# A change to a kernel

A Trainium2 kernel in raw Bass. Each change is traced through the code before it is run; then its result is given, and at the end why.

## The inputs

From the reference program:

~~~python
D_MODEL = 1024
BATCH = 1
SEQ = 256
DEPTH = 1
CHUNK = 64
CONV_WIDTH = 512
CONV_GROUPS = 8
CONV_TAPS = 3
N_HEADS = 8
HEAD_DIM = 64
ATTN_WIDTH = N_HEADS * HEAD_DIM
D_FF = 4 * D_MODEL
Q_BLOCK = 128
N_MOD = 6
EPS = 1e-6
IN_COLS = 3 * CONV_WIDTH + 3 * ATTN_WIDTH + 2 * D_MODEL
CONV_CH = 256
CONV_WIDTH_2 = 31
N_Q_HEADS = 12
N_KV_HEADS = 4
Q_PER_KV = N_Q_HEADS // N_KV_HEADS
NSA_WIDTH = N_Q_HEADS * HEAD_DIM
MIX_WIDTH = CONV_CH + NSA_WIDTH
KV_WIDTH = N_KV_HEADS * HEAD_DIM
CMP_LEN = 32
CMP_STRIDE = 16
CMP_HIDDEN = 256
SEL_BLOCK = 64
SEL_TOPK = 8
WINDOW = 512
Q_BLOCK_2 = 64
N_BRANCH = 3
FORCED_BONUS = 1000.0
D_FF_2 = -(-8 * D_MODEL // (3 * 256)) * 256
IN_COLS_2 = 2 * CONV_CH + NSA_WIDTH + 6 * KV_WIDTH + N_BRANCH * N_Q_HEADS
_drawn_inputs = setup_inputs
def setup_inputs(seed=0):
    out = dict(first_inputs(seed))
    for name, value in second_inputs(seed + 1).items():
        if name != "x":
            out[name + "_2"] = value
    return out
def setup_inputs(seed=0):
    import zlib
    import numpy as np
    out = dict(_drawn_inputs(seed))
    spreads = {}
    factors = {'b_ada': 3.136,
     'conv_b_2': 8.0,
     'conv_ln_g_2': 3.736,
     'conv_ln_b_2': 26.869,
     'cmp_k_pe_2': 48.864,
     'cmp_v_pe_2': 3.433}
    for name, (base, spread) in spreads.items():
        noise = np.random.default_rng([zlib.crc32(name.encode()), seed]).standard_normal(out[name].shape)
        drawn = base * np.exp(spread * noise) if base else spread * noise
        out[name] = jnp.asarray(drawn.astype(out[name].dtype))
    for name, factor in factors.items():
        out[name] = (out[name] * factor).astype(out[name].dtype)
    return out
~~~

## The kernel

This version passes the check below. Parts that the changes do not touch are left out, as marked.

~~~python
import math
import numpy as np
import concourse.bass as bass
from concourse import mybir
ALU = mybir.AluOpType
ACT = mybir.ActivationFunctionType
AX = mybir.AxisListType
F32 = mybir.dt.float32
F32R = mybir.dt.float32r
I32 = mybir.dt.int32
P = 128
CHUNK_COLS = 256
CHUNK_TILES = 8
N_RAW = 4
N_SPLIT = 3
# ... lines 16 to 28 left out
class Queues:
    def __init__(self, semaphores):
        self.sem = semaphores
# ... lines 32 to 34 left out
    def put(self, engine, issue, waits=(), signal=True):
        for sem, value in flat(waits):
# ... lines 37 to 43 left out
        sem = self.sem[engine]
        self.items[engine].append(lambda e: issue(e).then_inc(sem, 1))
        return (sem, self.count[engine])
    def load(self, engine, out, in_, sem, total, waits=()):
        self.put(engine, lambda e: e.dma_start(out, in_).then_inc(sem, 16), waits, signal=False)
        return (sem, total)
    def matmul(self, out, stationary, moving, start, stop, waits=(), signal=False):
        return self.put("pe", lambda e: e.matmul(out, stationary, moving, start=start, stop=stop,
                                                 skip_group_check=True), waits, signal)
    def transpose(self, out, in_, identity, waits=(), signal=False):
        return self.put("pe", lambda e: e.transpose(out, in_, identity), waits, signal)
    def act(self, out, in_, func, waits=(), scale=1.0, bias=None, accum=None):
        if bias is None:
            if accum is None:
                return self.put("act", lambda e: e.activation(out, in_, func, scale=scale), waits)
            return self.put("act", lambda e: e.activation(out, in_, func, scale=scale,
                                                          accum_out=accum), waits)
        if accum is None:
            return self.put("act", lambda e: e.activation(out, in_, func, scale=scale, bias=bias), waits)
        return self.put("act", lambda e: e.activation(out, in_, func, scale=scale, bias=bias,
                                                      accum_out=accum), waits)
    def tt(self, out, a, b, op, waits=(), engine="dve"):
        return self.put(engine, lambda e: e.tensor_tensor(out, a, b, op), waits)
    def ts(self, out, a, s1, op1, s2=None, op2=None, waits=(), engine="dve"):
        if op2 is None:
            return self.put(engine, lambda e: e.tensor_scalar(out, a, s1, None, op1), waits)
        return self.put(engine, lambda e: e.tensor_scalar(out, a, s1, s2, op1, op2), waits)
    def stt(self, out, a, s, b, op1, op2, waits=()):
        return self.put("dve", lambda e: e.scalar_tensor_tensor(out=out, in0=a, scalar=s, in1=b,
                                                                op0=op1, op1=op2), waits)
    def copy(self, out, in_, waits=(), engine="dve"):
        return self.put(engine, lambda e: e.tensor_copy(out, in_), waits)
    def recip(self, out, in_, waits=()):
        return self.put("dve", lambda e: e.reciprocal(out, in_), waits)
    def reduce(self, out, in_, op, waits=(), negate=False):
        return self.put("dve", lambda e: e.tensor_reduce(out, in_, AX.X, op, negate=negate), waits)
    def scan(self, out, a, b, initial, op1, op2, waits=()):
        return self.put("dve", lambda e: e.tensor_tensor_scan(out, a, b, initial, op1, op2), waits)
    def memset(self, out, value, waits=(), engine="dve"):
        return self.put(engine, lambda e: e.memset(out, value), waits)
def flat(waits):
    if waits is None:
# ... lines 86 to 91 left out
        self.hi, self.lo = hi, lo
        self.ready = [None] * tiles
class WeightStream:
    def __init__(self, q, raw, raw_sem, hi, lo):
        self.q, self.raw, self.raw_sem, self.hi, self.lo = q, raw, raw_sem, hi, lo
# ... lines 97 to 99 left out
        self.landed, self.raw_free, self.parts, self.split_free = [], [], [], []
    def add(self, source, split=True, use=None):
        rows, cols = source.shape
        assert rows % P == 0 and rows // P * cols <= CHUNK_TILES * CHUNK_COLS
        self.plan.append((source, use or split))
    def raw_view(self, n):
# ... lines 106 to 112 stand in the diff
                waits = self.raw_free[n - N_RAW] if n >= N_RAW else None
                source = self.plan[n][0].rearrange("(k p) c -> p k c", p=P)
                self.landed.append(self.q.load("sp", self.raw_view(n), source, self.raw_sem[n % N_RAW],
                                               16 * (n // N_RAW + 1), waits))
                self.raw_free.append(None)
# ... lines 118 to 123 stand in the diff
                    self.raw_free[n] = split(self.raw_view(n), self.landed[n])
                    if self.raw_free[n] is None:
                        return
                    self.parts.append(None)
                elif split:
                    slot = self.n_split % N_SPLIT
                    free = self.split_free[self.n_split - N_SPLIT] if self.n_split >= N_SPLIT else None
                    if self.n_split >= N_SPLIT and free is None:
                        return
                    kt, cols = source.shape[0] // P, source.shape[1]
                    hi = self.hi[slot][:, 0:kt * cols]
                    lo = self.lo[slot][:, 0:kt * cols]
                    raw = self.raw[n % N_RAW][:, 0:kt * cols]
                    t_hi = self.q.act(hi, raw, ACT.Copy, [self.landed[n], free])
                    t_lo = self.q.tt(lo, raw, hi.bitcast(F32), ALU.subtract, [t_hi, self.landed[n], free])
                    self.raw_free[n] = t_lo
                    shape = "p (k c) -> p k c"
                    self.parts.append((hi.rearrange(shape, k=kt), lo.rearrange(shape, k=kt),
                                       t_hi, t_lo, self.n_split))
                    self.n_split += 1
                    self.split_free.append(None)
                else:
                    self.parts.append(None)
                self.split += 1
                continue
            return
    def products(self, n):
        return sum(not callable(use) for _, use in self.plan[self.used:n])
    def next(self):
        self.ahead()
        while callable(self.plan[self.used][1]):
            self.used += 1
        self.used += 1
        return self.used - 1
    def done(self, n, ticket):
        if self.parts[n] is None:
            self.raw_free[n] = ticket
        else:
            self.split_free[self.parts[n][4]] = ticket
def build(nc, a, out):
    T, D = a["x"].shape[1], a["x"].shape[2]
    TT = T // P
    DT = D // P
# ... lines 167 to 169 left out
    HD = 64
# ... lines 171 to 173 left out
    CH2 = a["conv_b_2"].shape[1]
    TAPS2 = a["conv_w_2"].shape[1]
    KV = 4
    KVW = KV * HD
    QH = (a["w_out_2"].shape[1] - CH2) // HD
    PER_KV = QH // KV
    FF2 = a["w_down_2"].shape[1]
    CMP_LEN, CMP_HID = a["cmp_k_w1_2"].shape[1], a["cmp_k_w1_2"].shape[3]
    STRIDE = CMP_LEN // 2
    N_CHUNKS = T // STRIDE
    N_CMP = N_CHUNKS - 1
    assert T // 64 <= 8 and T <= 512
    INV_SQRT = HD ** -0.5
# ... lines 187 to 189 left out
    with fixed:
        def sem(name):
            return fixed.enter_context(nc.semaphore(name))
        def alloc(stack, name, shape, dt=F32):
            return stack.enter_context(nc.sbuf_tensor(name, shape, dt))
        q = Queues({name: sem("done_" + name) for name in ("sp", "pe", "act", "dve", "pool")})
        bank = [fixed.enter_context(nc.psum_tensor(f"bank{i}", [P, 512], F32)) for i in range(8)]
        bank_readers = [None] * 8
        SUMS = 3
# ... lines 199 to 201 left out
        stream = WeightStream(q, raw, [sem(f"raw_landed{i}") for i in range(N_RAW)], w_hi, w_lo)
        x_T = alloc(fixed, "x_T", [P, DT, T])
        act_hi = alloc(fixed, "act_hi", [P, DT, T], F32R)
        act_lo = alloc(fixed, "act_lo", [P, DT, T], F32R)
        wide = [alloc(fixed, f"wide{i}", [P, DT, T]) for i in range(3)]
        rms = alloc(fixed, "rms", [P, T])
        rstd = alloc(fixed, "rstd", [P, T])
        ident = alloc(fixed, "ident", [P, P])
# ... lines 210 to 212 left out
        rows = {0: [], 1: []}
# ... lines 214 to 229 left out
        row_tile = [alloc(fixed, f"row_tile{i}", [P, P]) for i in range(2)]
        col_tile = [alloc(fixed, f"col_tile{i}", [P, P]) for i in range(2)]
        def cols(name, first, n):
            part, at = row_at[name]
            return col_tile[part][:, at + first:at + first + n]
        mod_acc = [alloc(fixed, f"mod_acc{i}", [P, D]) for i in range(2)]
        mod = alloc(fixed, "mod", [P, 6 * DT])
        scale1 = alloc(fixed, "scale1", [P, DT])
        scale2 = alloc(fixed, "scale2", [P, DT])
        gain1 = alloc(fixed, "gain1", [P, DT])
        gain2 = alloc(fixed, "gain2", [P, DT])
# ... lines 241 to 253 left out
        at = 0
# ... lines 255 to 259 left out
        ADA_TILES = CHUNK_TILES * CHUNK_COLS // D
        ADA_CHUNKS = DT // ADA_TILES
# ... lines 262 to 282 left out
        SHIFT1, SCALE1, GATE1, SHIFT2, SCALE2, GATE2 = range(6)
# ... lines 284 to 308 left out
        at = 0
# ... lines 310 to 313 left out
        in2_order = ("cu", "cv", "q0", "ks", "g", "kw", "vs", "vw", "q1", "kc", "w1k0", "w1k1", "q2",
                     "vc", "w1v0", "w1v1")
        FIRST_HEAD_AFTER = in2_order.index("kw")
# ... lines 317 to 328 left out
        for s in columns("w_out_2", 0, D):
            stream.add(s)
        for c in range(0, FF2, CHUNK_COLS):
            for base in (0, FF2):
                for s in columns("w_gate_up_2", base + c, CHUNK_COLS):
# ... lines 334 to 348 stand in the diff
        ident_ready = q.put("pool", lambda e: e.affine_select(
            out=ident[:], in_=ident[:], compare_op=ALU.not_equal, fill=1.0, base=0,
            pattern=[[-1, P]], channel_multiplier=1), t)
        ones_ready = q.memset(ones[:], 1.0)
# ... lines 353 to 363 left out
                out=m, in_=m, compare_op=ALU.is_gt, fill=0.0, base=0,
                pattern=[[1, P]], channel_multiplier=-1), t)
        main_ring = [0, 1, 2]
        ring_pos = [0]
# ... lines 368 to 395 stand in the diff
                t = q.matmul(bank[b][:, k:k + 1], acc[:, k * P:(k + 1) * P], ones[:, 0:1], True, True,
                             [mod_chunk[v], ones_ready, bank_readers[b]], signal=(k == DT - 1))
            mod_acc_readers[v % 2], mod_acc_busy[v % 2] = t, False
            bank_readers[b] = q.tt(mod[:, v * DT:(v + 1) * DT], bank[b][:, 0:DT], cols("b_ada", v * DT, DT),
                                   ALU.add, [t, cols_ready])
            mod_vector[v] = bank_readers[b]
            return bank_readers[b]
# ... lines 403 to 409 left out
        def split_tiles(act, k, n, source, ready, free=None):
            t_hi = q.act(act.hi[:, k:k + n, :], source, ACT.Copy, [ready, free])
            t_lo = q.tt(act.lo[:, k:k + n, :], source, act.hi[:, k:k + n, :].bitcast(F32),
                        ALU.subtract, [t_hi, ready, free])
            for i in range(k, k + n):
                act.ready[i] = [t_hi, t_lo]
            return [t_hi, t_lo]
        squares = wide[2]
        pending_sums = []
        sums_done = [None]
# ... lines 420 to 435 stand in the diff
                      scale=1.0 / width, bias=eps[:, 0:1])
            bank_readers[SUMS] = t
            return q.recip(rstd[:], rms[:], [t, free])
        def preload(func):
# ... lines 440 to 464 stand in the diff
                for tt_ in range(TT):
# ... lines 466 to 481 stand in the diff
            v_nat = alloc(phase, "v_nat", [P, TT, ATTN])
            c_gate = alloc(phase, "c_gate", [P, CT, T])
            b_gate = alloc(phase, "b_gate", [P, CT, T])
            padded = alloc(phase, "padded", [P, CT, T + 2])
# ... lines 486 to 502 left out
            def stick_scores(h):
# ... lines 504 to 507 left out
                free = head.get(h - 2)
                t1 = q.act(beta[h % 2][:], bank[b][:, 0:3 * P], ACT.Sigmoid, [t, free], scale=INV_SQRT)
                t2 = q.act(nbeta[h % 2][:], bank[b][:, 0:3 * P], ACT.Sigmoid, [t, free], scale=-INV_SQRT)
# ... lines 511 to 592 left out
            for i in range(DT // 2):
                b = next_bank()
                t = product(b, mixed)
                s2 = slice(2 * i, 2 * i + 2)
# ... lines 597 to 600 left out
            for i in range(DT // 2):
                b = next_bank()
                t = product(b, heads_o)
                s2 = slice(2 * i, 2 * i + 2)
# ... lines 605 to 608 left out
                merged_ready = split_tiles(act, 2 * i, 2, gates[1][:, s2, :], t, act_free[0])
                between()
            t = q.ts(scale2[:], mod[:, SCALE2 * DT:(SCALE2 + 1) * DT], 1.0, ALU.add, waits=mod_vector[SCALE2])
            t2 = q.tt(scale2[:], scale2[:], cols("g_pre_mlp", 0, DT), ALU.mult, t)
# ... lines 613 to 647 stand in the diff
            hidden = Split(alloc(phase, "hidden_hi", [P, FT, T], F32R), alloc(phase, "hidden_lo", [P, FT, T], F32R), FT)
# ... lines 649 to 656 stand in the diff
                t = q.tt(r, r, r, ALU.mult, t)
                relu_free[i % 4] = split_tiles(hidden, 2 * i, 2, r, t)
# ... lines 659 to 674 stand in the diff
            q2 = alloc(phase, "q2", [HD, QH, T])
            keys = {n: alloc(phase, n + "_T", [HD, KV, T]) for n in ("ks", "kw")}
            vals = {n: alloc(phase, n + "_nat", [P, TT, KVW]) for n in ("vs", "vw")}
            gate = alloc(phase, "gate", [P, TT, 3 * QH])
            bias = alloc(phase, "bias", [P, QH, 3 * P])
# ... lines 680 to 691 left out
            C_ROWS = C_HEADS * N_CMP
# ... lines 693 to 697 left out
            free = mlp_done
            conv_u = wide[0][:, 0:CT2, :]
            conv_s = wide[0][:, CT2:2 * CT2, :]
# ... lines 701 to 707 left out
            N_WINDOWS = (KV + 1) * N_CHUNKS - 1
# ... lines 709 to 725 left out
            dist_c_ready = q.ts(dist_c[:], dist_ci[:], -0.5 * (CMP_LEN - 1), ALU.add, waits=[t, free])
# ... lines 727 to 741 left out
            cmp_zeros = q.memset(cmp_in[:, :, KV, :], 0.0, free, engine="pool")
            pad2_ready = q.memset(conv_pad[:, :, 0:PAD], 0.0, act.ready[DT - 1], engine="pool")
            ready = {}
            conv_done = [None] * CT2
# ... lines 746 to 752 stand in the diff
                    if eng == "dve":
                        t = q.stt(conv_acc[:, j, :], conv_pad[:, j, k:k + T], tap, conv_acc[:, j, :],
                                  ALU.mult, ALU.add, t)
                    else:
                        tmp = conv_tmp[:, k % 2, :]
                        tm = q.ts(tmp, conv_pad[:, j, k:k + T], tap, ALU.mult, waits=t if k > 2 else None, engine=eng)
# ... lines 759 to 767 left out
            def pair_tokens(name):
                waits = [ready[name], cmp_zeros, ready.get("cmp_in_free")]
                out_ = []
                for g in range(KV):
                    src = cmp_raw[g % 2 * HD:(g % 2 + 1) * HD, g // 2, :].rearrange(
                        "p (c l two) -> p two l c", two=2, l=STRIDE // 2)
                    for par in range(2):
                        o = cmp_in[par * HD:(par + 1) * HD, :, g, :]
                        if par:
                            out_.append(q.act(o, src[:, par], ACT.Copy, waits))
                        else:
# ... lines 779 to 785 stand in the diff
                src = stream.raw_view(c)
                dst = bank[SUMS][0:N_WINDOWS, 0:CMP_HID]
                for j in range(CHUNK_TILES):
                    first = half == 0 and j == 0
                    flat_in = cmp_in[:, j].rearrange("p g c -> p (g c)")
                    t = q.matmul(dst, flat_in[:, half:half + N_WINDOWS], src[:, j, :], first,
                                 half == 1 and j == CHUNK_TILES - 1,
                                 [stream.landed[c], ready["cmp_in"], bank_readers[SUMS] if first else None],
                                 signal=(j == CHUNK_TILES - 1))
# ... lines 795 to 799 left out
            def cmp_hidden():
# ... lines 801 to 805 left out
                src = bank[b][:, 0:2 * P].rearrange("p (m g c) -> p m g c", m=2, c=N_CHUNKS)
# ... lines 807 to 818 left out
            def cmp_values():
# ... lines 820 to 829 left out
                for h in range(QH):
                    g, i = h // PER_KV, h % C_HEADS
                    t2 = q.ts(vc_own[:, h, :], bank[b][0:C_ROWS, g * HD:(g + 1) * HD], own_rows[:, i:i + 1],
                              ALU.mult, waits=[t, own_ready])
                ready["vc"] = bank_readers[b] = t2
            def cmp_scores():
# ... lines 836 to 851 left out
                t = q.ts(stat_c[:], stat_c[:], MASK_LIMIT, ALU.max, waits=t)
# ... lines 853 to 855 left out
                t = q.ts(stat_c[:], stat_c[:], 1e-30, ALU.max, waits=t)
# ... lines 857 to 871 left out
            def conv_norm_begin():
# ... lines 873 to 875 left out
                t = bank_readers[SUMS] = q.ts(mean, bank[SUMS][:, 0:T], 1.0 / CH2, ALU.mult,
                                              waits=[t, ready["vc_nat_free"]])
                for j in range(CT2):
                    t2 = q.tt(conv_acc[:, j, :], conv_acc[:, j, :], mean, ALU.subtract, [t, conv_done[j]])
# ... lines 880 to 886 stand in the diff
                    t = q.tt(z, z, rstd[:], ALU.mult, [rstd_ready, ready["centred"]])
                    t = q.ts(z, z, cols("conv_ln_g_2", j, 1), ALU.mult, cols("conv_ln_b_2", j, 1), ALU.add, waits=t)
                    t = q.act(z, z, ACT.Silu, t)
                    split_tiles(act, j, 1, conv_acc[:, j:j + 1, :], t, act_free[0])
# ... lines 891 to 901 left out
            def softmax(h):
                g, par = h // PER_KV, h % N_HEADS_IN_FLIGHT
                ts_ = []
                for br, (kn, _) in enumerate(BR):
# ... lines 906 to 911 left out
                    for i, (lo_, hi_) in enumerate(((0, P), (P, 3 * P))):
                        c = 2 * br + i
                        t2 = q.reduce(neg_max[par][:, c:c + 1], sc[:, lo_:hi_], ALU.max,
# ... lines 915 to 918 left out
            def normalise(h):
                par = h % N_HEADS_IN_FLIGHT
                tot = total[par]
                t = q.ts(tot[:], tot[:], 1e-30, ALU.max, waits=exps[h])
# ... lines 923 to 926 left out
                for br in range(2):
                    for i, (lo_, hi_) in enumerate(((0, P), (P, 3 * P))):
                        c = 2 * br + i
                        sc = score[2 * par + br]
                        out_.append(q.ts(sc[:, lo_:hi_], sc[:, lo_:hi_], tot[:, c:c + 1], ALU.mult, waits=t,
# ... lines 932 to 946 left out
            def attend(h, probs_T_ready):
                g, par, base = h // PER_KV, h % 2, h % 2 * HD
                o = bank[O2_BANK][base:base + HD, :]
                for br, (_, vn) in enumerate(BR):
# ... lines 951 to 953 left out
                    t = q.matmul(o[:, P:T], v[:, 1, g * HD:(g + 1) * HD], p_T[:, 2 * P:3 * P], False, br == 1,
                                 signal=True)
# ... lines 956 to 960 left out
            def head_step(h):
                if 2 <= h <= QH + 1:
                    probs_T[h - 2] = turn(h - 2, probs[h - 2])
                if h < QH:
                    softmax(h)
                if 1 <= h <= QH:
# ... lines 967 to 1007 stand in the diff
            def background(engine, n):
                while n and work[engine]:
                    try:
                        next(work[engine][0])
                        n -= 1
# ... lines 1013 to 1024 stand in the diff
            for h in range(QH + 3):
                head_step(h)
                background("dve", 3)
# ... lines 1028 to 1033 left out
            for i in range(QH // 2):
                b = next_bank()
                for h in (2 * i, 2 * i + 1):
                    base = h % 2 * HD
                    t = q.matmul(bank[b][base:base + HD, 0:T], vc_own[:, h, :], pc_T[:, h // C_HEADS, :], True, True,
                                 [ready["vc"], ready["pc_T"], bank_readers[b]], signal=True)
                t = bank_readers[b] = q.tt(heads_o2[i], heads_o2[i], bank[b][:, 0:T], ALU.add, [t, ready["o", i]])
# ... lines 1041 to 1046 stand in the diff
            s2 = slice(2 * i, 2 * i + 2)
# ... lines 1048 to 1079 stand in the diff
        out_v = out_nat[:].rearrange("p k t -> p (k t)").rearrange("p (t d) -> p t d", t=TT)
        fin = []
        for k in range(DT):
            fin.append(q.stt(normed[:, k, :], x_T[:, k, :], cols("final_norm", k, 1), rstd[:], ALU.mult, ALU.mult,
                             [rstd_ready, x_ready[k]]))
        n_stores = 0
        for tt_ in range(TT):
            for k in range(0, DT, 4):
# ... lines 1088 to 1097 left out
                q.load("sp", out[0, tt_ * P:(tt_ + 1) * P, k * P:(k + 4) * P], out_v[:, tt_, k * P:(k + 4) * P],
                       out_sem, 16 * n_stores, t)
        q.put("sp", lambda e: e.wait_ge(out_sem, 16 * n_stores), signal=False)
# ... lines 1101 to 1103 left out
        def _(e):
# ... lines 1105 to 1141 left out
~~~

## The check

Each version is built for the chip and then run in the instruction-level simulator with its race detector on. The run must end, and the outputs must be finite and agree with the reference within bounds. A version can fail by a data race, a semaphore race, a deadlock, NaN or inf, wrong values, a read of memory that it has not written, or a refusal by the build. The simulator fills memory that was never written with NaN and refuses most reads of bytes that still belong to an earlier tile.

## Change 1, to the kernel above

~~~diff
--- before.py
+++ after.py
@@ -106,7 +106,7 @@
         source, _ = self.plan[n]
         kt, cols = source.shape[0] // P, source.shape[1]
         return self.raw[n % N_RAW][:, 0:kt * cols].rearrange("p (k c) -> p k c", k=kt)
-    def ahead(self):
+    def ahead(self, limit=None):
         while True:
             n = self.loaded
             if n < len(self.plan) and (n < N_RAW or self.raw_free[n - N_RAW] is not None):
@@ -118,6 +118,8 @@
                 self.loaded += 1
                 continue
             n = self.split
+            if limit is not None and n >= limit:
+                return
             if n < self.loaded and self.products(n) < N_SPLIT:
                 source, split = self.plan[n]
                 if callable(split):
@@ -334,15 +336,18 @@
                     stream.add(s)
         for s in columns("w_down_2", 0, D):
             stream.add(s)
-        rows_sem, x_sem, w2_sem, out_sem = sem("rows_landed"), sem("x_landed"), sem("w2_landed"), sem("stored")
+        rows_sem = [sem("rows0_landed"), sem("rows1_landed")]
+        x_sem, w2_sem, out_sem = sem("x_landed"), sem("w2_landed"), sem("stored")
         x_nat = wide[0]
         x_nat_v = x_nat[:].rearrange("p k t -> p (k t)").rearrange("p (t d) -> p t d", t=TT)
-        n_rows = sum(len(r) for r in rows.values())
+        def load_rows(part):
+            n = len(rows[part])
+            for at, source in rows[part]:
+                ticket = q.load("act", row_tile[part][at:at + source.shape[0], :], source, rows_sem[part], 16 * n)
+            return ticket
+        rows_landed = [load_rows(0)]
         x_landed = q.load("act", x_nat_v, a["x"][0].rearrange("(t p) d -> p t d", p=P), x_sem, 16)
-        for part in (0, 1):
-            for at, source in rows[part]:
-                rows_landed = q.load("act", row_tile[part][at:at + source.shape[0], :], source,
-                                     rows_sem, 16 * n_rows)
+        rows_landed.append(load_rows(1))
         for dst, name in ((w2k, "cmp_k_w2_2"), (w2v, "cmp_v_w2_2")):
             w2_landed = q.load("act", dst[:], w(name).rearrange("(m p) d -> p m d", p=P), w2_sem, 32)
         t = q.memset(ident[:], 0.0, engine="pool")
@@ -368,28 +373,40 @@
         def next_bank():
             ring_pos[0] += 1
             return main_ring[ring_pos[0] % len(main_ring)]
+        def passes(n, b, act, k, start, stop, tokens_first=False, k0=0):
+            hi, lo, t_hi, t_lo, _ = stream.parts[n]
+            kt, n_cols = hi.shape[1], hi.shape[2]
+            first, ticket = start and k == 0, None
+            last_m = (TT if tokens_first else n_cols // P) - 1
+            for m in range(last_m + 1):
+                for wp, ap, t_w in ((hi, act.hi, t_hi), (hi, act.lo, t_hi), (lo, act.hi, t_lo)):
+                    if tokens_first:
+                        dst = bank[b][:, m * n_cols:(m + 1) * n_cols]
+                        lhs, rhs = ap[:, k0 + k, m * P:(m + 1) * P], wp[:, k, :]
+                    else:
+                        dst = bank[b][:, m * T:(m + 1) * T]
+                        lhs, rhs = wp[:, k, m * P:(m + 1) * P], ap[:, k0 + k, :]
+                    ticket = q.matmul(dst, lhs, rhs, first, stop and k == kt - 1 and wp is lo,
+                                      [t_w, act.ready[k0 + k], bank_readers[b] if first else None],
+                                      signal=(k == kt - 1 and m == last_m and wp is lo))
+                    first = False
+            return ticket
         def product(b, act, k0=0, start=True, stop=True, tokens_first=False):
             n = stream.next()
-            hi, lo, t_hi, t_lo, _ = stream.parts[n]
-            kt, n_cols = hi.shape[1], hi.shape[2]
-            first = start
-            for k in range(kt):
-                last_m = (TT if tokens_first else n_cols // P) - 1
-                for m in range(last_m + 1):
-                    for wp, ap, t_w in ((hi, act.hi, t_hi), (hi, act.lo, t_hi), (lo, act.hi, t_lo)):
-                        if tokens_first:
-                            dst = bank[b][:, m * n_cols:(m + 1) * n_cols]
-                            lhs, rhs = ap[:, k0 + k, m * P:(m + 1) * P], wp[:, k, :]
-                        else:
-                            dst = bank[b][:, m * T:(m + 1) * T]
-                            lhs, rhs = wp[:, k, m * P:(m + 1) * P], ap[:, k0 + k, :]
-                        ticket = q.matmul(dst, lhs, rhs, first, stop and k == kt - 1 and wp is lo,
-                                          [t_w, act.ready[k0 + k], bank_readers[b] if first else None],
-                                          signal=(k == kt - 1 and m == last_m and wp is lo))
-                        first = False
+            for k in range(stream.parts[n][0].shape[1]):
+                ticket = passes(n, b, act, k, start, stop, tokens_first, k0)
             stream.done(n, ticket)
             flush_sums()
             return ticket
+        def two_products(b0, b1, act):
+            n0, n1 = stream.next(), stream.next()
+            for k in range(DT):
+                t0 = passes(n0, b0, act, k, True, True)
+                t1 = passes(n1, b1, act, k, True, True)
+            stream.done(n0, t0)
+            stream.done(n1, t1)
+            flush_sums()
+            return [t0, t1]
         def modulation_sum(v):
             b, acc = next_bank(), mod_acc[v % 2]
             for k in range(DT):
@@ -420,16 +437,17 @@
         def flush_sums():
             while pending_sums:
                 pending_sums.pop(0)()
-        def norm_begin(k, n, source, ready, free=None, last=DT - 1, pair_add=True):
-            t = q.act(squares[:, k:k + n, :], source, ACT.Square, [ready, free])
-            if n == 2 and pair_add:
-                t = q.tt(squares[:, k, :], squares[:, k, :], squares[:, k + 1, :], ALU.add, t)
-            def sum_(t=t):
+        def norm_begin(k, n, source, ready, free=None, last=DT - 1, pair_add=None):
+            t_squares = t = q.act(squares[:, k:k + n, :], source, ACT.Square, [ready, free])
+            if pair_add:
+                t = q.tt(squares[:, k, :], squares[:, k, :], squares[:, k + 1, :], ALU.add, t, engine=pair_add)
+            def sum_():
                 for i in range(k, k + (1 if pair_add else n)):
-                    final = i == last or (n == 2 and pair_add and k + 1 == last)
+                    final = i == last or (pair_add is not None and k + 1 == last)
                     sums_done[0] = q.matmul(bank[SUMS][:, 0:T], ones[:], squares[:, i, :], i == 0, final,
                                             [t, ones_ready, bank_readers[SUMS] if i == 0 else None], signal=True)
             pending_sums.append(sum_)
+            return t_squares
         def norm_end(width, free=None):
             flush_sums()
             t = q.act(rms[:], bank[SUMS][:, 0:T], ACT.Sqrt, [sums_done[0], eps_ready, free],
@@ -440,25 +458,34 @@
             return q.act(scratch1[:], eps[:], func, eps_ready)
         act = Split(act_hi, act_lo, DT)
         act_free = [None]
-        def modulated(scale, shift, rstd_ready, x_ready, more):
-            y = wide[1]
-            for k in range(0, DT, 2):
-                ts_ = []
-                for i in (k, k + 1):
-                    t = q.stt(y[:, i, :], x_T[:, i, :], scale[:, i:i + 1], rstd[:], ALU.mult, ALU.mult,
-                              [rstd_ready, x_ready[i], more])
-                    if shift is not None:
-                        t = q.act(y[:, i, :], y[:, i, :], ACT.Identity, [t, more], bias=shift[:, i:i + 1])
-                    ts_.append(t)
-                split_tiles(act, k, 2, y[:, k:k + 2, :], ts_, act_free[0])
-        for part in (0, 1):
+        y = wide[1]
+        scaled = [None] * DT
+        def scale_tile(k, scale, waits):
+            scaled[k] = q.stt(y[:, k, :], x_T[:, k, :], scale[:, k:k + 1], rstd[:], ALU.mult, ALU.mult, waits)
+        def shift_tile_high(k, shift, shift_ready):
+            act.ready[k] = [q.act(act.hi[:, k, :], y[:, k, :], ACT.Identity, [scaled[k], shift_ready, act_free[0]],
+                                  bias=shift[:, k:k + 1])]
+        def shift_tile_low(k, shift, shift_ready):
+            act.ready[k].append(q.stt(act.lo[:, k, :], y[:, k, :], shift[:, k:k + 1], act.hi[:, k, :].bitcast(F32),
+                                      ALU.add, ALU.subtract, [act.ready[k], scaled[k], shift_ready, act_free[0]]))
+        def scaled_parts(k, n, gain, ready):
+            for i in range(k, k + n):
+                t_hi = q.act(act.hi[:, i, :], x_T[:, i, :], ACT.Copy, [ready, cols_ready, act_free[0]],
+                             scale=gain[:, i:i + 1])
+                act.ready[i] = [t_hi, q.stt(act.lo[:, i, :], x_T[:, i, :], gain[:, i:i + 1],
+                                            act.hi[:, i, :].bitcast(F32), ALU.mult, ALU.subtract,
+                                            [t_hi, ready, cols_ready, act_free[0]])]
+        rstd_2 = rstd[:].rearrange("p (o t) -> p o t", o=1).to_broadcast([P, 2, T])
+        def transpose_rows(part):
+            b = next_bank()
             n = sum(s.shape[0] for _, s in rows[part])
-            t = q.transpose(bank[part][:, 0:n], row_tile[part][0:n, :], ident[0:n, 0:n],
-                            [rows_landed, ident_ready], signal=True)
-            cols_ready = q.copy(col_tile[part][:, 0:n], bank[part][:, 0:n], t)
-            bank_readers[part] = cols_ready
+            t = q.transpose(bank[b][:, 0:n], row_tile[part][0:n, :], ident[0:n, 0:n],
+                            [rows_landed[part], ident_ready, bank_readers[b]], signal=True)
+            bank_readers[b] = q.copy(col_tile[part][:, 0:n], bank[b][:, 0:n], t)
+            return bank_readers[b]
+        cols_ready = transpose_rows(0)
+        stream.ahead(2)
         x_ready = [None] * DT
-        sums = None
         for k in range(0, DT, 2):
             b = next_bank()
             for j in range(2):
@@ -466,16 +493,23 @@
                     t = q.transpose(bank[b][:, j * T + tt_ * P:j * T + (tt_ + 1) * P],
                                     x_nat_v[:, tt_, (k + j) * P:(k + j + 1) * P], ident[:],
                                     [x_landed, ident_ready, bank_readers[b]], signal=(j + tt_ == 2))
-            t = q.copy(x_T[:, k:k + 2, :], bank[b][:].rearrange("p (k t) -> p k t", k=2), t)
-            bank_readers[b] = t
-            x_ready[k] = x_ready[k + 1] = t
-            norm_begin(k, 2, x_T[:, k:k + 2, :], t)
+            src = bank[b][:].rearrange("p (k t) -> p k t", k=2)
+            t2 = x_ready[k] = x_ready[k + 1] = q.act(x_T[:, k:k + 2, :], src, ACT.Copy, t)
+            bank_readers[b] = [t2, norm_begin(k, 2, src, t)]
+        cols1_ready = transpose_rows(1)
         rstd_ready = norm_end(D)
-        stream.ahead()
-        mod_ready = [modulation_sum(v) for v in (SCALE1, SHIFT1)]
-        t = q.ts(scale1[:], mod[:, DT:2 * DT], 1.0, ALU.add, waits=mod_ready)
+        stream.ahead(ADA_CHUNKS + 1)
+        t = modulation_sum(SCALE1)
+        t = q.ts(scale1[:], mod[:, DT:2 * DT], 1.0, ALU.add, waits=t)
         t = q.tt(scale1[:], scale1[:], cols("g_pre_mix", 0, DT), ALU.mult, t)
-        modulated(scale1, mod[:, 0:DT], rstd_ready, x_ready, t)
+        stream.ahead(2 * ADA_CHUNKS)
+        for k in range(DT):
+            scale_tile(k, scale1, [rstd_ready, x_ready[k], t])
+        stream.ahead(2 * ADA_CHUNKS + 1)
+        t_shift = modulation_sum(SHIFT1)
+        for k in range(DT):
+            shift_tile_high(k, mod[:, 0:DT], t_shift)
+            shift_tile_low(k, mod[:, 0:DT], t_shift)
         preload(ACT.Sigmoid)
         with mixer1 as phase:
             qk_T = [alloc(phase, f"{n}_T", [P, HEADS // 2, T]) for n in "qk"]
@@ -613,35 +647,46 @@
             t1 = q.tt(gain1[:], mod[:, GATE1 * DT:(GATE1 + 1) * DT], cols("g_post_mix", 0, DT), ALU.mult,
                       mod_vector[GATE1])
             mod_ready = [t1, t2, mod_vector[SHIFT2]]
-        def residual_norm(source, gain, rstd_ready):
+        def residual_norm(source, gain, rstd_ready, then=None):
             ready = []
             for k in range(DT):
                 t = q.stt(source[:, k, :], source[:, k, :], gain[:, k:k + 1], rstd[:], ALU.mult, ALU.mult,
                           [rstd_ready, mod_ready])
-                t = q.tt(x_T[:, k, :], x_T[:, k, :], source[:, k, :], ALU.add, t,
-                         engine="pool" if k in (1, 3, 5) else "dve")
+                t = q.tt(x_T[:, k, :], x_T[:, k, :], source[:, k, :], ALU.add, t)
                 ready.append(t)
                 if k % 2:
-                    norm_begin(k - 1, 2, x_T[:, k - 1:k + 1, :], ready[-2:], rstd_ready, pair_add=False)
-            return ready, ready
+                    if then:
+                        then(k - 1, ready[-2:])
+                    norm_begin(k - 1, 2, x_T[:, k - 1:k + 1, :], ready[-2:], rstd_ready,
+                               pair_add="pool" if k < DT - 1 else None)
+            return ready
+        def branch_tiles(branch, i, b, t, free=None):
+            src = bank[b][:].rearrange("p (k t) -> p k t", k=2)
+            t_squares = norm_begin(2 * i, 2, src, t, free, pair_add="dve" if i < DT // 2 - 1 else None)
+            bank_readers[b] = q.act(branch[:, 2 * i:2 * i + 2, :], src, ACT.Copy, [t, free, t_squares])
+            return bank_readers[b]
         branch = wide[0]
         for i in range(DT // 2):
             b = next_bank()
             t = act_free[0] = product(b, act)
-            s2 = slice(2 * i, 2 * i + 2)
-            t = bank_readers[b] = q.copy(branch[:, s2, :], bank[b][:].rearrange("p (k t) -> p k t", k=2), t)
-            norm_begin(2 * i, 2, branch[:, s2, :], t, merged_ready)
+            branch_tiles(branch, i, b, t, merged_ready)
             between()
         rstd_ready = norm_end(D)
-        x_ready, t = residual_norm(branch, gain1, rstd_ready)
-        rstd_ready = norm_end(D, t)
-        modulated(scale2, mod[:, 3 * DT:4 * DT], rstd_ready, x_ready, mod_ready)
+        x_ready = residual_norm(branch, gain1, rstd_ready)
+        rstd_ready = norm_end(D, x_ready)
+        shift2 = mod[:, SHIFT2 * DT:(SHIFT2 + 1) * DT]
+        for k in range(DT + 2):
+            if k < DT:
+                scale_tile(k, scale2, [rstd_ready, x_ready[k], mod_ready])
+                shift_tile_high(k, shift2, mod_ready)
+            if k >= 2:
+                shift_tile_low(k - 2, shift2, mod_ready)
         def accumulate_tiles(source, n_tiles, evacuate):
             for i in range(DT // 2):
                 b = next_bank()
                 for r in range(0, n_tiles, CHUNK_TILES):
                     t = product(b, source, k0=r, start=(r == 0), stop=(r + CHUNK_TILES >= n_tiles))
-                bank_readers[b] = evacuate(i, bank[b][:].rearrange("p (k t) -> p k t", k=2), t)
+                evacuate(i, b, t)
             return t
         with ExitStack() as phase:
             FT = FF // P
@@ -649,8 +694,15 @@
             relu = [wide[0][:, 2 * i:2 * i + 2, :] for i in range(4)]
             relu_free = [x_ready[DT - 1]] * 4
             for i in range(FT // 2):
-                b = next_bank()
-                t = act_free[0] = product(b, act)
+                if i == 0:
+                    b_next, b = next_bank(), next_bank()
+                    t_next, t = act_free[0] = two_products(b_next, b, act)
+                    b, b_next, t, t_next = b_next, b, t_next, t
+                elif i == 1:
+                    b, t = b_next, t_next
+                else:
+                    b = next_bank()
+                    t = act_free[0] = product(b, act)
                 r = relu[i % 4]
                 t = bank_readers[b] = q.act(r, bank[b][:].rearrange("p (k t) -> p k t", k=2), ACT.Relu,
                                             [t, relu_free[i % 4]])
@@ -659,16 +711,13 @@
                 between()
             mod_ready = q.tt(gain2[:], mod[:, GATE2 * DT:], cols("g_post_mlp", 0, DT), ALU.mult, mod_vector[GATE2])
             branch = wide[1]
-            def evacuate(i, src, t):
-                t = q.copy(branch[:, 2 * i:2 * i + 2, :], src, [t, act_free[0]])
-                norm_begin(2 * i, 2, branch[:, 2 * i:2 * i + 2, :], t)
-                return t
+            def evacuate(i, b, t):
+                branch_tiles(branch, i, b, t, act_free[0])
             mlp_done = accumulate_tiles(hidden, FT, evacuate)
         rstd_ready = norm_end(D)
-        x_ready, t = residual_norm(branch, gain2, rstd_ready)
-        rstd_ready = norm_end(D, t)
-        modulated(cols("attn_norm_2", 0, DT), None, rstd_ready, x_ready, cols_ready)
-        preload(ACT.Sigmoid)
+        def attn_parts(k, ready):
+            scaled_parts(k, 2, cols("attn_norm_2", 0, DT), ready)
+        x_ready = residual_norm(branch, gain2, rstd_ready, then=attn_parts)
         with ExitStack() as phase:
             CT2 = CH2 // P
             PAD = TAPS2 - 1
@@ -746,7 +795,7 @@
             def mixer_conv(j):
                 eng = "pool" if j == 0 else "dve"
                 t = q.ts(conv_acc[:, j, :], conv_pad[:, j, 0:T], cols("conv_w_2", j, 1), ALU.mult,
-                         cols("conv_b_2", j, 1), ALU.add, waits=[ready["pad"], pad2_ready, cols_ready], engine=eng)
+                         cols("conv_b_2", j, 1), ALU.add, waits=[ready["pad"], pad2_ready, cols1_ready], engine=eng)
                 for k in range(1, TAPS2):
                     yield
                     tap = cols("conv_w_2", k * CT2 + j, 1)
@@ -779,7 +828,7 @@
                             out_.append(q.copy(o, src[:, par], waits))
                 ready["cmp_raw_free"] = list(out_)
                 out_.append(q.copy(cmp_in[:, :, KV, 0:2], cols(f"cmp_{name[0]}_pe_2", 0, CMP_LEN // 2).rearrange(
-                    "p (s l) -> p l s", s=2), [cols_ready, waits]))
+                    "p (s l) -> p l s", s=2), [cols1_ready, waits]))
                 ready["cmp_in"] = out_
             def compress(half):
                 c = stream.next()
@@ -880,7 +929,7 @@
                     norm_begin(j, 1, conv_acc[:, j:j + 1, :], t2, ready["cmp_raw_free"], last=CT2 - 1)
                 ready["centred"] = t2
             def conv_norm_end():
-                rstd_ready = norm_end(CH2)
+                rstd_ready = norm_end(CH2, ready["rstd_free"])
                 preload(ACT.Silu)
                 for j in range(CT2):
                     z = conv_acc[:, j, :]
@@ -967,41 +1016,51 @@
                     probs[h - 1] = normalise(h - 1)
                 if 3 <= h:
                     attend(h - 3, probs_T[h - 3])
-            def chunk(name):
+            def chunk(name, b=None, t=None):
                 if name.startswith("w1"):
                     compress(int(name[3]))
                     return
-                b = next_bank()
-                t = product(b, act, tokens_first=(name in ("vs", "vw", "g")))
-                act_free[0] = t
+                if b is None:
+                    b = next_bank()
+                    t = act_free[0] = product(b, act, tokens_first=(name in ("vs", "vw", "g")))
                 src = bank[b][:].rearrange("p (k t) -> p k t", k=2)
+                t = [t, rstd_ready]
                 if name == "cu":
-                    t = ready["cu"] = q.copy(conv_u, src, [t, x_ready, rstd_ready])
+                    t = ready["cu"] = q.tt(conv_u, src, rstd_2, ALU.mult, [t, x_ready])
                 elif name == "cv":
-                    t = q.act(conv_s, src, ACT.Sigmoid, t)
+                    t = q.tt(conv_s, src, rstd_2, ALU.mult, [t, x_ready])
                     bank_readers[b] = t
-                    ready["pad"] = q.tt(conv_pad[:, :, PAD:], conv_u, conv_s, ALU.mult,
-                                        [t, ready["cu"], act.ready[DT - 1]])
+                    t = q.act(conv_s, conv_s, ACT.Sigmoid, t)
+                    ready["pad"] = q.tt(conv_pad[:, :, PAD:], conv_u, conv_s, ALU.mult, [t, ready["cu"]])
                     work["dve"].append(mixer_conv(1))
                     work["pool"].append(mixer_conv(0))
+                    return
                 elif name in ("kc", "vc"):
-                    t = ready[name] = q.act(cmp_raw, src, ACT.Copy, [t, rstd_ready, ready.get("cmp_raw_free")])
+                    t = ready[name] = ready["rstd_free"] = q.tt(cmp_raw, src, rstd_2, ALU.mult,
+                                                                [t, ready.get("cmp_raw_free")])
                     pair_tokens(name)
                 elif name[0] == "q":
                     for j in range(4):
                         s_ = bank[b][j % 2 * HD:(j % 2 + 1) * HD, j // 2 * T:(j // 2 + 1) * T]
-                        t2 = q.act(q2[:, 4 * int(name[1]) + j, :], s_, ACT.Copy, [t, free])
+                        t2 = q.tt(q2[:, 4 * int(name[1]) + j, :], s_, rstd[j % 2 * HD:(j % 2 + 1) * HD, :],
+                                  ALU.mult, [t, free])
                     t = ready[name] = t2
                 elif name in ("ks", "kw"):
                     for g in range(KV):
                         s_ = bank[b][g % 2 * HD:(g % 2 + 1) * HD, g // 2 * T:(g // 2 + 1) * T]
-                        t2 = q.copy(keys[name][:, g, :], s_, [t, free])
+                        t2 = q.tt(keys[name][:, g, :], s_, rstd[g % 2 * HD:(g % 2 + 1) * HD, :], ALU.mult, [t, free])
                     t = ready[name] = t2
                 elif name in ("vs", "vw"):
-                    t = ready[name] = q.copy(vals[name][:], src, [t, free])
+                    for tt_ in range(TT):
+                        t2 = q.ts(vals[name][:, tt_, :], src[:, tt_, :], rstd_col[:, tt_:tt_ + 1], ALU.mult,
+                                  waits=[t, rstd_col_ready, free])
+                    t = ready[name] = t2
                 else:
-                    t = ready["g"] = q.act(gate[:], bank[b][:, 0:TT * 3 * QH].rearrange(
-                        "p (t c) -> p t c", t=TT), ACT.Sigmoid, [t, free])
+                    for tt_ in range(TT):
+                        t2 = q.ts(gate[:, tt_, :], bank[b][:, tt_ * 3 * QH:(tt_ + 1) * 3 * QH],
+                                  rstd_col[:, tt_:tt_ + 1], ALU.mult, waits=[t, rstd_col_ready, free])
+                    t = t2
+                    ready["g"] = q.act(gate[:], gate[:], ACT.Sigmoid, t)
                     preload(ACT.Exp)
                 bank_readers[b] = t
             work = {"dve": [bias_tables()], "pool": []}
@@ -1013,12 +1072,27 @@
                     except StopIteration:
                         work[engine].pop(0)
             main_ring[:] = [0, 1]
+            rstd_col = alloc(phase, "rstd_col", [P, TT])
             chunks = list(in2_order[FIRST_HEAD_AFTER + 1:])
             stages = {chunks.index("w1k1") + 1: cmp_hidden, chunks.index("w1k1") + 2: cmp_keys,
                       chunks.index("w1k1") + 3: cmp_scores, chunks.index("w1k1") + 4: cmp_turn,
                       chunks.index("w1v1") + 1: cmp_hidden, chunks.index("w1v1") + 2: cmp_values,
                       QH: conv_norm_begin, QH + 1: conv_norm_end}
-            for name in in2_order[:FIRST_HEAD_AFTER + 1]:
+            b0, b1 = next_bank(), next_bank()
+            t0, t1 = act_free[0] = two_products(b0, b1, act)
+            rstd_ready = norm_end(D, x_ready)
+            background("dve", 2)
+            preload(ACT.Sigmoid)
+            chunk("cu", b0, t0)
+            chunk("cv", b1, t1)
+            b = next_bank()
+            for tt_ in range(TT):
+                t = q.transpose(bank[b][:, tt_ * P:(tt_ + 1) * P], rstd[:, tt_ * P:(tt_ + 1) * P], ident[:],
+                                [rstd_ready, bank_readers[b]], signal=(tt_ == TT - 1))
+            rstd_col_ready = bank_readers[b] = q.copy(
+                rstd_col[:], bank[b][:, 0:TT * P].rearrange("p (k t) -> p k t", k=TT)[:, :, 0], [t, free])
+            assert in2_order[0:2] == ("cu", "cv")
+            for name in in2_order[2:FIRST_HEAD_AFTER + 1]:
                 background("dve", 6)
                 background("pool", 2)
                 chunk(name)
@@ -1041,6 +1115,7 @@
                 split_tiles(act, CT2 + i, 1, heads_o2[i].rearrange("p (k t) -> p k t", k=1), t, act_free[0])
             preload(ACT.Sqrt)
             mixer2_done = list(act.ready)
+        ffn_tiles = []
         for i in range(DT // 2):
             b = next_bank()
             t = act_free[0] = product(b, act)
@@ -1048,32 +1123,39 @@
             t = bank_readers[b] = q.tt(x_T[:, s2, :], x_T[:, s2, :], bank[b][:].rearrange("p (k t) -> p k t", k=2),
                                        ALU.add, t)
             x_ready[2 * i] = x_ready[2 * i + 1] = t
-            norm_begin(2 * i, 2, x_T[:, s2, :], t)
-        rstd_ready = norm_end(D)
-        modulated(cols("ffn_norm_2", 0, DT), None, rstd_ready, x_ready, cols_ready)
-        preload(ACT.Silu)
+            ffn_tiles.append((2 * i, t))
+            norm_begin(2 * i, 2, x_T[:, s2, :], t, pair_add="dve")
+        for k, t in ffn_tiles:
+            scaled_parts(k, 2, cols("ffn_norm_2", 0, DT), t)
         with ExitStack() as phase:
             FT = FF2 // P
             hidden = Split(alloc(phase, "hidden2_hi", [P, FT, T], F32R), alloc(phase, "hidden2_lo", [P, FT, T], F32R), FT)
             silu = [wide[0][:, 2 * i:2 * i + 2, :] for i in range(4)]
             silu_free = [mixer2_done] * 4
             for i in range(FT // 2):
-                b = next_bank()
-                t = product(b, act)
+                b, b_up = next_bank(), next_bank()
+                if i == 0:
+                    t, t_up = act_free[0] = two_products(b, b_up, act)
+                    rstd_ready = norm_end(D)
+                    preload(ACT.Silu)
+                else:
+                    t = product(b, act)
                 s_ = silu[i % 4]
-                t_silu = bank_readers[b] = q.act(s_, bank[b][:].rearrange("p (k t) -> p k t", k=2), ACT.Silu,
-                                                 [t, silu_free[i % 4]])
-                b = next_bank()
-                t = act_free[0] = product(b, act)
-                t = bank_readers[b] = q.tt(s_, bank[b][:].rearrange("p (k t) -> p k t", k=2), s_, ALU.mult,
-                                           [t, t_silu])
+                t = bank_readers[b] = q.tt(s_, bank[b][:].rearrange("p (k t) -> p k t", k=2), rstd_2, ALU.mult,
+                                           [t, rstd_ready, silu_free[i % 4]])
+                t = q.act(s_, s_, ACT.Silu, t)
+                t = q.tt(s_, s_, rstd_2, ALU.mult, [t, rstd_ready], engine="pool")
+                if i:
+                    t_up = act_free[0] = product(b_up, act)
+                t = bank_readers[b_up] = q.tt(s_, bank[b_up][:].rearrange("p (k t) -> p k t", k=2), s_, ALU.mult,
+                                              [t, t_up])
                 silu_free[i % 4] = split_tiles(hidden, 2 * i, 2, s_, t)
             preload(ACT.Sqrt)
-            def evacuate2(i, src, t):
-                t = q.tt(x_T[:, 2 * i:2 * i + 2, :], x_T[:, 2 * i:2 * i + 2, :], src, ALU.add, t)
+            def evacuate2(i, b, t):
+                x_tiles = x_T[:, 2 * i:2 * i + 2, :]
+                t = bank_readers[b] = q.tt(x_tiles, x_tiles, bank[b][:].rearrange("p (k t) -> p k t", k=2), ALU.add, t)
                 x_ready[2 * i] = x_ready[2 * i + 1] = t
-                norm_begin(2 * i, 2, x_T[:, 2 * i:2 * i + 2, :], t)
-                return t
+                norm_begin(2 * i, 2, x_tiles, t, pair_add="dve" if i < DT // 2 - 1 else None)
             accumulate_tiles(hidden, FT, evacuate2)
         rstd_ready = norm_end(D)
         normed, out_nat = wide[1], wide[0]
~~~

### Trace

1. The hunks in order.
- `ahead(limit)`: early return before a split; touches raw and split slots.
- Row loads: two semaphores, `rows0_landed` and `rows1_landed`, with the x load between them.
- `passes`, `two_products`: the k body of `product` is factored out, and two banks are interleaved over k.
- `norm_begin`: `pair_add` becomes None or an engine name; it returns the Square ticket.
- `scale_tile`, `shift_tile_*`, `scaled_parts` replace `modulated`; they touch `wide[1]`, act_hi and act_lo.
- `transpose_rows` takes ring banks; x_T is now written by ACT, and the squares read PSUM.
- `residual_norm`, `branch_tiles`: adds move to DVE and pair sums to Pool or DVE.
- MLP 1: the first two chunks are interleaved.
- Mixer 2: activations are not multiplied by rstd; in `chunk`, the evacuation of each product with `act` applies it. `rstd_col` is new.
- FFN 2: the same deferral, with one Pool multiply.

2. Row semaphores. `load_rows(0)` issues n0 loads with total `16 * n`, n = n0, on its own semaphore; part 1 likewise. Each total equals every increment on that semaphore, so no partial mix meets the wait. The transposes wait `rows_landed[part]`. `rows_landed` is a list before it is indexed, and its second entry is appended before `transpose_rows(1)`.

3. Early stream calls. ADA_TILES = 2048/1024 = 2 and ADA_CHUNKS = 4. `ahead(2)` loads 0..3, splits 0, loads 4, splits 1, loads 5, then returns at n = 2. `ahead(5)` splits 2, 3, 4, so if SCALE1 is planned first its four chunks are issued before `modulation_sum(SCALE1)`. `ahead(8)` and `ahead(9)` finish SHIFT1 and chunk 8. Could chunk 8 block? A blocked callable returns None and `ahead` leaves. The plan order lies in left-out lines; the limits fit it.

4. First norm. k = 0: ACT copies the bank to x_T, then ACT squares the same bank; both readers are in `bank_readers[b] = [t2, norm_begin(...)]`. Both are ACT, so no two engines share the bank. `pair_add` is None: sums start at i = 0 and are final at i == 7. Complete.

5. `pair_add` cases. In residual, k - 1 = 0, 2, 4 uses "pool", giving one matmul each; pair 6 has None, giving i = 6 and 7, final at 7. `branch_tiles`: i = 0..2 "dve", i = 3 None, final at 7. Mixer 2 output: all "dve", pair 6 final by `k + 1 == last`. The convolution has n = 1 and `last=CT2 - 1`, final at 1. The closure reads the last `t`, which is the Pool or DVE ticket, so the matmul waits for the in-place add. Pool's operands are SBUF.

6. Shift tiles. High is ACT `Identity(y + shift)`; low is `(y + shift) - hi` on DVE, waiting `act.ready[k]`, which already holds the high ticket. In the second use low lags by two: k = 2 makes low 0, k = 9 makes low 7. All eight get two tickets before the first product. `branch = wide[1]` later overwrites y under `act_free[0]`, a product that waited both tickets of all tiles.

7. `two_products` and slots. Does the second `next()` find its split? At n0 the three split slots can hold n0, n0+1 and n0+2. On the second call the split of n0+3 needs `split_free` of n0, which is None, so `ahead` returns with n1 in place. Could a blocked modulation callable sit between n0 and n1 in MLP 1? Only GATE2 remains there, on accumulator 5 % 2 = 1, and SHIFT2, its former user, was consumed for `mod_ready`. The `between` lines are left out. Banks: A and B are taken, the swap makes b = A; a modulation sum in `between` takes C, not the held B.

8. PSUM flags. `first = start and k == 0` starts each bank once, at k = 0, m = 0; the other half overwrites on cleared bits. Bank B's start does not clear bank A. The signal falls at k = 7, last m, on the lo pass, so t0 and t1 are real tickets.

9. Mixer 2 entry. `act_parts` are written under `act_free[0]`, the last MLP input product. hi = x·gain by ACT with a [P,1] scale, lo on DVE; both operands are SBUF. `main_ring` has two entries, so b0 and b1 differ. `two_products` flushes the pending sums, then `norm_end(D, x_ready)` rewrites rms and rstd after the last residual read. `cu` and `cv` wait for it.

10. Has a wait lost its meaning? `act.ready[DT - 1]` guards the memset of `conv_pad`; before, it also implied that rstd and so the sums were finished. Now it implies only that the additions from `wide[1]` are done: DVE runs in order, and `t_lo` of tile 7 follows the add of k = 7. If `conv_pad` is in `wide[1]` this suffices; in `wide[2]` it would race with squares. The allocation is in left-out lines. The convolution norm writes squares under `cmp_raw_free`, which points to `cmp_raw` as the tenant of `wide[2]`, and `cmp_raw` still waits `rstd_ready`. The question stays open but leans safe.

11. `rstd_col`. Transposing the rstd slice, equal on every row, puts token values on partitions; column 0 of each 128-block is read as [P, 2]. `vs`, `vw` and `g` have tokens on partitions, so a per-partition scalar is right; `cu`, `q`, `ks` and `kc` have tokens on the free axis, so `rstd_2` or `rstd` slices are right. Slices start at partition 0 or 64, matching PSUM; each `tt` has one SBUF and one PSUM input, so the Trainium skill's limit of one PSUM tensor input and its two-SBUF quadrant hazard are both respected.

12. Overwriting rstd. `norm_end(CH2, ready["rstd_free"])` waits the `vc` multiply on DVE. `vc` is the last rstd user in `in2_order`; earlier users are DVE and complete in order, and the PE transposes were waited on by the `rstd_col` copy. Chunks after "kw" number ten and the conv norm stage is QH = 12. The scheduling lines are unseen, but a missing key would need `vc` to be late.

13. FFN 2. silu(gate·rstd)·rstd·up equals the reference form. Chain: DVE, ACT, Pool, then DVE waits the Pool ticket and `t_up`. For i > 0 the stream order is gate then up, as planned. `mixer2_done` is a copied list, so `scaled_parts` does not alter it. The final recip over rstd is after Pool's last read, because DVE waited for it. `evacuate2` writes x_T after products that depend on the ACT and DVE reads.

14. Table of part 1 columns. `conv_w_2` and `cmp_*_pe_2` wait `cols1_ready`. Other names may be in part 1 and wait only `cols_ready`, but `cols1_ready` is a DVE copy ahead of every `rstd_ready`, and those consumers come after one.

15. Weighing. No certain fault was met. The riskiest access is the early `conv_pad` memset against squares, resting on a placement not printed; next is the new reuse of rstd, closed by `norm_end(CH2, ready["rstd_free"])`. A data race would be the likeliest failure. The forecast is a pass.

Verdict before the run: it passes the check (chance of passing: 77 in 100).

### Result

The version passed the check.

## Why change 1 passed

A near version failed with a data race:

~~~text
PsumBankConflict: PSUM bank conflict (core 0): Activation READ(bank1) and the earlier DVE READ(bank1) both use PSUM bank 1, partitions 0-31, and nothing orders them: the earlier instruction is DVE instruction #187 and engine Activation is only synchronized with DVE instructions through #181.
Prior Instruction I-7779 : DVE TensorCopy wait:S[done_pe]>=77 out=[dt.float32@wide0_set+1536:[[2048, 128], [1, 512]]] in=[dt.float32@bank1_set:[[512, 128], [1, 512]]]  update:S[done_dve]++1
[cut]
~~~

From that version to this one:

~~~diff
--- before.py
+++ after.py
@@ -664,5 +664,5 @@
             src = bank[b][:].rearrange("p (k t) -> p k t", k=2)
             t_squares = norm_begin(2 * i, 2, src, t, free, pair_add="dve" if i < DT // 2 - 1 else None)
-            bank_readers[b] = [q.copy(branch[:, 2 * i:2 * i + 2, :], src, [t, free]), t_squares]
+            bank_readers[b] = q.act(branch[:, 2 * i:2 * i + 2, :], src, ACT.Copy, [t, free, t_squares])
             return bank_readers[b]
         branch = wide[0]
~~~

The easiest place to break was `branch_tiles`, where one finished PSUM bank is read twice: once by the Square in `norm_begin`, once by the copy into `branch`. In the near version the copy was `q.copy(...)` on DVE with waits `[t, free]`, and the Square on Activation had the same waits. At i = 3, where `pair_add` is None and so no pair add on DVE waits for the Square ahead of the copy, both could start once the product finished, and neither waited for the other.

The message shows this. The prior instruction is a DVE TensorCopy from `bank1` to `wide0_set+1536`. With rows of 2048 and T = 256, 1536 is tile 6, so this is the copy for i = 3 in the first branch loop. The opposing Activation READ of bank1 is likely that pass's Square. Activation was synchronized with DVE only through #181, and the copy is #187. Listing both tickets in `bank_readers[b]` protects only the bank's next writer.

The rule comes from the message and the PSUM skill page: two engines must not access one bank and quadrant at once, reads against reads included. In this version `q.act(branch[:, 2 * i:2 * i + 2, :], src, ACT.Copy, [t, free, t_squares])` puts both reads on Activation and makes the copy wait for the Square. `norm_begin` supplies that ticket through `return t_squares`.

On a chip. No chip run of this version is shown, and a pass in the simulator leaves that open.

The trace in hindsight. The forecast was right, but no step closed the deciding risk. Step 4 applied the correct rule, "Both are ACT, so no two engines share the bank", only to the first norm. Step 5 examined `branch_tiles` for its pair sums alone and did not look at its two bank reads or the `t_squares` wait.

Step 9 has a wrong name: "`act_parts` are written"; the function is `attn_parts`. The counts recomputed hold: four ADA chunks, ten chunks after "kw", low tile 7 at k = 9.

Steps 3, 10, 12 and 14 lean on left-out lines, and step 10 guesses that `cmp_raw` lies in `wide[2]`. The pass settles for the simulator the early `conv_pad` memset, which step 15 ranked riskiest, and the rstd reuse. It does not show where those buffers lie.

To carry over. When a change lets a second instruction read a PSUM bank directly, check that both readers sit on one engine or that one waits for the other's ticket. A list of both tickets for the next writer does not order the two reads.
